# A change to a kernel

A Trainium2 kernel in raw Bass. Each change is traced through the code before it is run; then its result is given, and at the end why.

## The inputs

From the reference program:

~~~python
D_MODEL = 2048
BATCH = 1
SEQ = 256
DEPTH = 1
CHUNK = 64
D_MIX = D_MODEL
HEAD_DIM = 128
D_A = D_MIX // 2
D_B = D_MIX - D_A
H_A = D_A // HEAD_DIM
H_B = D_B // HEAD_DIM
LEFT_CHUNKS = 8
BAND = (LEFT_CHUNKS + 1) * CHUNK
MAX_REL = 128
IDX_H = 16
IDX_D = 64
TOPK_MAX = 256
Q_BLOCK = 128
EPS = 1e-6
SPLIT_SIZES = [D_A, D_A, D_A, D_A, D_B, D_B, D_B, D_B, IDX_H * IDX_D, IDX_D, IDX_H]
D_IN = sum(SPLIT_SIZES)
kernel_name = "hybrid_chunked_relpos_dsa_block"
_drawn_inputs = setup_inputs
def setup_inputs(seed: int = 0) -> dict:
    key = jax.random.key(seed)
    kx, kg, kin, krb, kout, kf = jax.random.split(key, 6)
    x = jax.random.normal(kx, (BATCH, SEQ, D_MODEL), jnp.float32)
    norm_gain = 1.0 + 0.01 * jax.random.normal(kg, (DEPTH, D_MODEL), jnp.float32)
    w_in = jax.random.normal(kin, (DEPTH, D_MODEL, D_IN), jnp.float32) * (D_MODEL ** -0.5)
    rel_bias = 0.5 * jax.random.normal(krb, (DEPTH, H_A, 2 * MAX_REL + 1), jnp.float32)
    w_out = jax.random.normal(kout, (DEPTH, D_MIX, D_MODEL), jnp.float32) * (D_MIX ** -0.5)
    final_gain = 1.0 + 0.01 * jax.random.normal(kf, (D_MODEL,), jnp.float32)
    return {"x": x, "norm_gain": norm_gain, "w_in": w_in, "rel_bias": rel_bias,
            "w_out": w_out, "final_gain": final_gain}
def setup_inputs(seed=0):
    import zlib
    import numpy as np
    out = dict(_drawn_inputs(seed))
    spreads = {}
    factors = {}
    for name, (base, spread) in spreads.items():
        noise = np.random.default_rng([zlib.crc32(name.encode()), seed]).standard_normal(out[name].shape)
        drawn = base * np.exp(spread * noise) if base else spread * noise
        out[name] = __import__('jax').numpy.asarray(drawn.astype(out[name].dtype))
    for name, factor in factors.items():
        out[name] = (out[name] * factor).astype(out[name].dtype)
    return out
~~~

## The kernel

This version passes the check below. Parts that the changes do not touch are left out, as marked.

~~~python
import concourse.bass as bass
from concourse import mybir
from contextlib import ExitStack
P = 128
D = 2048
T = 256
TM = T // P
KT = D // P
CB = 512
HD = 128
HEADS = 8
CHUNK = 64
MAX_REL = 128
IDX_H, IDX_D = 16, 64
TOP = 64
EPS = 1e-6
NARROW = IDX_D + IDX_H
QK_SCALE = HD ** -0.5
IDX_SCALE = IDX_H ** -0.5 * IDX_D ** -0.5
BIG = 1e30
MASKED = -1e30
NOT_ADMITTED = -1e38
TAKEN = -3e38
G_QI, G_QB, G_KB, G_V, G_QKA, G_GATE, G_OUT, G_END = 0, 2, 4, 6, 10, 14, 18, 22
UK = 2
UNITS = KT // UK
RING = 4
AHEAD = RING
def hybrid_block(nc, xT, x, norm_gain, w_blocks, w_narrow, rel_bias, wo_blocks, final_gain, out):
    f32 = mybir.dt.float32
    f32r = mybir.dt.float32r
    ALU = mybir.AluOpType
    ACT = mybir.ActivationFunctionType
    AX = mybir.AxisListType
    ds = bass.ds
    with ExitStack() as ctx:
        def sb(name, shape, dt=f32):
            return ctx.enter_context(nc.sbuf_tensor(name, shape, dt))
        def pb(name, shape):
            return ctx.enter_context(nc.psum_tensor(name, shape, f32))
        def sem(name):
            return ctx.enter_context(nc.semaphore(name))
        w_raw = sb("w_raw", [P, RING, UK * CB])
        w_hi = sb("w_hi", [P, RING, UK, CB], f32r)
        w_lo = sb("w_lo", [P, RING, UK, CB], f32r)
        nw_raw = sb("nw_raw", [P, KT * NARROW])
        nw_hi = sb("nw_hi", [P, KT, NARROW], f32r)
        nw_lo = sb("nw_lo", [P, KT, NARROW], f32r)
        a_hi = sb("a_hi", [P, KT, T], f32r)
        a_lo = sb("a_lo", [P, KT, T], f32r)
        v = sb("v", [P, 4, TM, CB])
        x_nat = v[:, :, :, :].rearrange("p b m c -> p (b m c)").rearrange("p (m d) -> p m d", m=TM)
        o = sb("o", [P, 4, TM, CB])
        z_gain = o[:, :, :, :].rearrange("p b m c -> p (b m c)").rearrange("p (m d) -> p m d", m=TM)
        qk = sb("qk", [P, 8, 2 * T])
        qiT = sb("qiT", [P, 4, 2 * T])
# ... lines 57 to 71 left out
        dist0 = sb("dist0", [P, P])
        bias = sb("bias", [P, HEADS, T])
        bias_ext = sb("bias_ext", [HEADS, 3 * P])
        bias_row = sb("bias_row", [HEADS, 2 * MAX_REL + 1])
        neg_slope = sb("neg_slope", [P, HEADS])
        qscale = sb("qscale", [P, 1])
        ones = sb("ones", [P, 1])
        p1 = sb("p1", [P, 2, T])
        p0 = sb("p0", [P, 2, P])
        pT1 = sb("pT1", [P, 2, 2, P])
        pT0 = sb("pT0", [P, 2, P])
        neg_max = sb("neg_max", [P, 2, 2])
        p_sum = sb("p_sum", [P, 2, 2])
        p_inv = sb("p_inv", [P, 2, 2])
        t_gate = sb("t_gate", [P, TM, CB])
        z = sb("z", [P, TM, CB])
        ident = sb("ident", [P, P])
        gain = sb("gain", [P, KT])
        fgain = sb("fgain", [P, D])
        ssq = sb("ssq", [P, TM])
        rstd = sb("rstd", [P, TM])
        half_rstd = sb("half_rstd", [P, TM])
        zsq = sb("zsq", [P, TM, 4])
        zrstd = sb("zrstd", [P, TM])
        xT_land = qk[:, :, :].rearrange("p c t -> p (c t)").rearrange("p (k t) -> p k t", k=KT)
        acc = pb("acc", [P, 4 * CB])
        aux = [pb(f"aux{i}", [P, CB]) for i in range(4)]
        w_landed = [sem(f"w_landed{s}") for s in range(RING)]
        hi_done = sem("hi_done")
        lo_done = sem("lo_done")
        mm_done = sem("mm_done")
        first_landed = sem("first_landed")
        xT_landed = [sem(f"xT_landed{c}") for c in range(UNITS)]
        nw_landed = sem("nw_landed")
        gain_landed = sem("gain_landed")
        row_landed = sem("row_landed")
        fgain_landed = sem("fgain_landed")
        ext_ready = sem("ext_ready")
        ext_stored = sem("ext_stored")
        bias_landed = sem("bias_landed")
        res_landed = sem("res_landed")
        out_landed = sem("out_landed")
        cleared = sem("cleared")
        patterned = sem("patterned")
        eps_ready = sem("eps_ready")
# ... lines 117 to 123 left out
        ssq_done = sem("ssq_done")
        var_done = sem("var_done")
        std_done = sem("std_done")
        rstd_done = sem("rstd_done")
# ... lines 128 to 137 left out
        isum_done = sem("isum_done")
        isum_step = sem("isum_step")
        top_step = sem("top_step")
        pen_step = sem("pen_step")
        bias_masked = sem("bias_masked")
        scored = sem("scored")
        biased = sem("biased")
        max_done = sem("max_done")
        exp_done = sem("exp_done")
        inv_done = sem("inv_done")
        pt_done = sem("pt_done")
        pv_done = sem("pv_done")
        o_out = sem("o_out")
        tanh_done = sem("tanh_done")
        y_done = sem("y_done")
        ytr_done = sem("ytr_done")
        yhi_done = sem("yhi_done")
        ylo_done = sem("ylo_done")
        zsq_done = sem("zsq_done")
        zg_done = sem("zg_done")
        tail_done = sem("tail_done")
        fin_sum = sem("fin_sum")
        fin_std = sem("fin_std")
        fin_rstd = sem("fin_rstd")
        fin_ready = [sem("fin_ready0"), sem("fin_ready1")]
        bias_dram = nc.dram_tensor("bias_dram", (P, HEADS, T), f32, kind="Internal").ap()
        AUX01_INDEX, AUX01_PAIRS, AUX01_Y = 2, 10, 18
        AUX23_BLOCKS, AUX23_B, AUX23_A, AUX23_Y = 0, 6, 14, 18
        HALF = CHUNK
        def flat(t):
            return t.rearrange("p a b -> p (a b)")
        v_flat = v[:, :, :, :].rearrange("p b m c -> p (b m c)")
        o_flat = o[:, :, :, :].rearrange("p b m c -> p (b m c)")
        qnow_flat = flat(q_now[:, :, :])
        nhi_flat, nlo_flat = flat(nw_hi[:, :, :]), flat(nw_lo[:, :, :])
        ki_hi, ki_lo = nhi_flat[:, 0:2 * T], nlo_flat[:, 0:2 * T]
        qi_hi, qi_lo = nhi_flat[:, 2 * T:4 * T], nlo_flat[:, 2 * T:4 * T]
        sq_sum, sq_x = o_flat[:, 0:UK * T], o_flat[:, UK * T:2 * UK * T]
        PAIR = 2 * HD
        VECTOR_QUARTERS = ((0, 0), (0, 1), (1, 0))
        def place(pair, m):
            return (pair // 2) * (TM * CB) + (pair % 2) * PAIR + m * CB
        block = ctx.enter_context(nc.Block())
        @block.sync
        def _(sp):
            def load(u, src):
                sp.dma_start(w_raw[:, u % RING, :], src).then_inc(w_landed[u % RING], 16)
            sp.dma_start(gain[:, :], norm_gain).then_inc(gain_landed, 16)
            sp.dma_start(xT_land[:, 0, :], xT[:, 0, :]).then_inc(first_landed, 16)
            sp.dma_start(w_raw[:, 0, 0:CB], w_blocks[0, 0, :, 0:CB]).then_inc(first_landed, 16)
            sp.dma_start(xT_land[:, 1, :], xT[:, 1, :]).then_inc(xT_landed[0], 16)
            sp.dma_start(w_raw[:, 0, CB:2 * CB], w_blocks[0, 0, :, CB:2 * CB]).then_inc(w_landed[0], 16)
            for u in range(1, UNITS):
                k = slice(UK * u, UK * u + UK)
                sp.dma_start(xT_land[:, k, :], xT[:, k, :]).then_inc(xT_landed[u], 16)
                if u >= RING:
                    sp.wait_ge(lo_done, u - RING + 1)
                load(u, w_blocks[0, u, :, :])
            sp.dma_start(nw_raw[:, :], w_narrow).then_inc(nw_landed, 16)
            with sp.Fori(1, G_OUT) as g:
                for u in range(UNITS):
                    sp.wait_ge(lo_done, g * UNITS + (u - RING + 1))
                    load(u, w_blocks[ds(g, 1), u, :, :].rearrange("o p c -> (o p) c"))
            with sp.Fori(G_OUT, G_END) as g:
                for u in range(UNITS):
                    sp.wait_ge(lo_done, g * UNITS + (u - RING + 1))
                    load(u, wo_blocks[ds(g - G_OUT, 1), u, :, :].rearrange("o p c -> (o p) c"))
            for n, (m, h) in enumerate(VECTOR_QUARTERS):
                c = slice(h * (D // 2), (h + 1) * (D // 2))
                sp.wait_ge(fin_ready[1], n + 1)
                sp.dma_start(out[m * P:m * P + P, c], z_gain[:, m, c]).then_inc(out_landed, 16)
            sp.wait_ge(out_landed, 64)
        @block.gpsimd
        def _(pool):
            pool.dma_start(bias_row[:, :], rel_bias).then_inc(row_landed, 16)
            nc.gpsimd.memset(ki_bd[:, :, :], 0.0).then_inc(cleared, 1)
            nc.gpsimd.memset(ident[:, :], 0.0).then_inc(cleared, 1)
            nc.gpsimd.memset(ones[:, :], 1.0).then_inc(cleared, 1)
            nc.gpsimd.memset(qscale[:, :], QK_SCALE).then_inc(cleared, 1)
            for h in range(HEADS):
                nc.gpsimd.memset(neg_slope[:, h:h + 1], -(2.0 ** (-8.0 * (h + 1) / HEADS))).then_inc(cleared, 1)
            pool.wait_ge(cleared, 4 + HEADS)
            nc.gpsimd.affine_select(out=ident[:, :], in_=ident[:, :], compare_op=ALU.not_equal, fill=1.0,
                                    base=0, pattern=[[-1, P]], channel_multiplier=1).then_inc(patterned, 1)
            nc.gpsimd.iota(dist[:, :], pattern=[[-1, T]], base=P, channel_multiplier=1,
                           allow_small_or_imprecise_dtypes=True).then_inc(patterned, 1)
            pool.wait_ge(first_landed, 32)
            for u in range(UNITS):
                pool.wait_ge(xT_landed[u], 16)
                x_u = flat(xT_land[:, UK * u:UK * u + UK, :])
                if u == 0:
                    nc.gpsimd.tensor_tensor(sq_sum, x_u, x_u, ALU.mult).then_inc(sq_step, 1)
                    continue
                pool.wait_ge(sq_step, 2 * u - 1)
                nc.gpsimd.tensor_tensor(sq_x, x_u, x_u, ALU.mult).then_inc(sq_step, 1)
                pool.wait_ge(sq_step, 2 * u)
                nc.gpsimd.tensor_tensor(sq_sum, sq_sum, sq_x, ALU.add).then_inc(sq_step, 1)
            def split_q(i):
                pool.wait_ge(aux_read[2], AUX23_BLOCKS + 1 + i // 2)
                pool.wait_ge(aux_read[3], AUX23_BLOCKS + 1 + i // 2)
                chunk = qiT[:, i, :]
                nc.gpsimd.tensor_tensor(qi_hi, chunk, ones[:, :].broadcast_to((P, 2 * T)),
                                        ALU.mult).then_inc(qhi_done, 1)
                pool.wait_ge(qhi_done, i + 1)
                nc.gpsimd.tensor_tensor(qi_lo, chunk, qi_hi.bitcast(f32), ALU.subtract).then_inc(qnow_ready, 1)
# ... lines 243 to 251 left out
            pool.wait_ge(ext_stored, 16)
            pool.dma_start(bias[:, :, :], bias_dram).then_inc(bias_landed, 16)
            pool.dma_start(fgain[:, :], final_gain.partition_broadcast(P)).then_inc(fgain_landed, 16)
            def scaled(chunk):
                nc.gpsimd.tensor_tensor(qnow_flat, flat(qk[:, ds(chunk, 1), :]),
                                        qscale[:, :].broadcast_to((P, 2 * T)), ALU.mult).then_inc(qnow_ready, 1)
            pool.wait_ge(iscored, 2 * 4)
            pool.wait_ge(aux_read[2], AUX23_B)
# ... lines 260 to 272 left out
        def _(pe):
            def mm3(dst, k, m, hi, lo, start, stop):
                t = slice(m * P, m * P + P)
                nc.tensor.matmul(dst, a_hi[:, k, t], hi, start=start, stop=False)
                nc.tensor.matmul(dst, a_hi[:, k, t], lo, start=False, stop=False)
                return nc.tensor.matmul(dst, a_lo[:, k, t], hi, start=False, stop=stop)
            def unit(g, u):
                if u == 0 and not (isinstance(g, int) and g < 2):
                    pe.wait_ge(acc_out[0], g - 1)
                    pe.wait_ge(acc_out[1], g - 1)
                pe.wait_ge(lo_done, g * UNITS + (u + 1))
                for kk in range(UK):
                    k = u * UK + kk
                    for m in range(TM):
                        dst = acc[:, ds((g % 2) * (TM * CB) + m * CB, CB)]
                        last = mm3(dst, k, m, w_hi[:, u % RING, kk, :], w_lo[:, u % RING, kk, :],
                                   k == 0, k == KT - 1)
                last.then_inc(mm_done, 1)
            def transposes(tb, g, used):
                pe.wait_ge(acc_out[0], g + 1)
                pe.wait_ge(acc_out[1], g + 1)
                for half in range(2):
                    if used is not None:
                        pe.wait_ge(aux_read[2 + half], used)
                    for h in range(2):
                        for m in range(TM):
                            c = (2 * half + h) * HD
                            last = nc.tensor.transpose(aux[2 + half][:, h * T + m * P:h * T + m * P + P],
                                                       stage[:, m, c:c + HD], ident[:, :])
                    last.then_inc(tr_done, 1)
# ... lines 303 to 335 left out
            pe.wait_ge(aux_read[0], 1)
            pe.wait_ge(var_done, 1)
            for m in range(TM):
                last = nc.tensor.transpose(aux[1][:, m * P:m * P + NARROW], narrow[:, m * P:m * P + P],
# ... lines 340 to 351 left out
                def index_pair(c):
                    pe.wait_ge(klo_done, 1)
                    pe.wait_ge(qnow_ready, i + 1)
                    pe.wait_ge(aux_read[0], 2 * i + (AUX01_INDEX + c))
                    pe.wait_ge(aux_read[1], 2 * i + (AUX01_INDEX + c))
                    for n, (q, k) in enumerate(((qi_hi, ki_hi), (qi_hi, ki_lo), (qi_lo, ki_hi))):
                        nc.tensor.matmul(aux[0][:, :], q[:, c * T + P:c * T + T], k, start=(n == 0), stop=(n == 2))
                    for n, (q, k) in enumerate(((qi_hi, ki_hi), (qi_hi, ki_lo), (qi_lo, ki_hi))):
                        last = nc.tensor.matmul(aux[1][:, 0:2 * P], q[:, c * T:c * T + P],
                                                k.rearrange("p (h t) -> p h t", h=2)[:, :, 0:P],
                                                start=(n == 0), stop=(n == 2))
                    last.then_inc(iscored, 1)
# ... lines 364 to 378 left out
            def score_pair(pair, k_chunk):
                pe.wait_ge(qnow_ready, pair + 5)
                pe.wait_ge(aux_read[0], pair + AUX01_PAIRS)
                pe.wait_ge(aux_read[1], pair + AUX01_PAIRS)
                for h in range(2):
                    nc.tensor.matmul(aux[0][:, h * T:h * T + T], q_now[:, h, P:T],
                                     flat(qk[:, ds(k_chunk, 1), h * T:h * T + T]), start=True, stop=True)
                for h in range(2):
                    last = nc.tensor.matmul(aux[1][:, h * P:h * P + P], q_now[:, h, 0:P],
                                            flat(qk[:, ds(k_chunk, 1), h * T:h * T + P]), start=True, stop=True)
                last.then_inc(scored, 1)
            def transpose_pair(pair, used2):
                pe.wait_ge(exp_done, pair + 1)
                pe.wait_ge(aux_read[2], used2)
                for h in range(2):
                    for kt in range(TM):
                        c = (2 * h + kt) * P
                        nc.tensor.transpose(aux[2][:, c:c + P], p1[:, h, kt * P:kt * P + P], ident[:, :])
                for h in range(2):
                    last = nc.tensor.transpose(aux[1][:, h * P:h * P + P], p0[:, h, :], ident[:, :])
                last.then_inc(pt_done, 1)
            def value_pair(pair, used2, used3):
# ... lines 401 to 403 left out
                for h in range(2):
                    for kt in range(TM):
                        nc.tensor.matmul(aux[3][:, h * HD:h * HD + HD], pT1[:, h, kt, :],
                                         v_flat[:, ds(place(pair, kt) + h * HD, HD)],
                                         start=(kt == 0), stop=(kt == TM - 1))
                for h in range(2):
                    last = nc.tensor.matmul(aux[3][:, (2 + h) * HD:(3 + h) * HD], pT0[:, h, :],
                                            v_flat[:, ds(place(pair, 0) + h * HD, HD)], start=True, stop=True)
                last.then_inc(pv_done, 1)
            with pe.Fori(0, 4) as i:
# ... lines 414 to 424 left out
                unit(g + 1, 1)
                transposes(None, g, used + 1)
            def gate_block(g, i):
                used = i + AUX23_A
                unit(g, 2)
                pe.wait_ge(aux_read[2], (i // 2) * 2 + (AUX23_B + 6))
                pe.wait_ge(aux_read[3], (i // 2) * 2 + (AUX23_B + 6))
                score_pair(i + 4, i + 4)
                for u in (3, 4, 5):
                    unit(g, u)
                transpose_pair(i + 4, used)
                unit(g, 6)
                value_pair(i + 4, used, used)
                unit(g, 7)
# ... lines 439 to 443 left out
            def y_transposes(q):
                pe.wait_ge(y_done, 2 * (q // 2) + 2)
                if q < 4:
                    pe.wait_ge(aux_read[q], AUX01_Y if q < 2 else AUX23_Y)
                else:
                    pe.wait_ge(ylo_done, q - 3)
                for kk in range(UK):
                    for m in range(TM):
                        c = (q % 2) * PAIR + kk * HD
                        last = nc.tensor.transpose(aux[q % 4][:, kk * T + m * P:kk * T + m * P + P],
                                                   o[:, q // 2, m, c:c + HD], ident[:, :])
                last.then_inc(ytr_done, 1)
            for q in range(4):
                y_transposes(q)
            for u in range(UNITS):
                pe.wait_ge(ylo_done, u + 1)
                unit(G_OUT, u)
                if u < 4:
                    y_transposes(u + 4)
            with pe.Fori(G_OUT + 1, G_END - 1) as g:
                for u in range(UNITS):
                    unit(g, u)
            g = G_END - 1
            for u in range(UNITS - RING):
                unit(g, u)
            for m in range(TM):
                for u in range(UNITS - RING, UNITS):
                    pe.wait_ge(lo_done, g * UNITS + (u + 1))
                    for kk in range(UK):
                        k = u * UK + kk
                        bank = ((g % 2) * TM + m) * CB
                        last = mm3(acc[:, bank:bank + CB], k, m, w_hi[:, u % RING, kk, :], w_lo[:, u % RING, kk, :],
                                   False, k == KT - 1)
                last.then_inc(tail_done, 1)
        @block.scalar
        def _(act):
            def split_hi(g, c):
                u = c % UNITS
                s = u % RING
                act.wait_ge(w_landed[s], g * (16 * UNITS // RING) + 16 * (c // RING + 1))
                if not (isinstance(g, int) and g * UNITS + c < RING):
                    act.wait_ge(mm_done, g * UNITS + (c - RING + 1))
                nc.scalar.activation(flat(w_hi[:, s, :, :]), w_raw[:, s, :], ACT.Copy).then_inc(hi_done, 1)
            def block_out(g, dst, tr=None):
                act.wait_ge(mm_done, g * UNITS + UNITS)
                if tr is not None:
                    act.wait_ge(tr_done, tr)
                nc.scalar.activation(dst, acc[:, ds((g % 2) * (TM * CB), CB)], ACT.Copy,
                                     scale=rstd[:, 0:1]).then_inc(acc_out[0], 1)
            def first_half_out(tb, dst):
                act.wait_ge(tr_done, 2 * tb + 1)
                nc.scalar.activation(dst, aux[2][:, :], ACT.Copy).then_inc(aux_read[2], 1)
            nc.scalar.preload_act_table(ACT.Exp)
            act.wait_ge(gain_landed, 16)
            def a_part(k):
                nc.scalar.activation(a_hi[:, k, :], xT_land[:, k, :], ACT.Copy,
                                     scale=gain[:, k:k + 1]).then_inc(ahi_done, 1)
            act.wait_ge(first_landed, 32)
            a_part(0)
            nc.scalar.activation(w_hi[:, 0, 0, :], w_raw[:, 0, 0:CB], ACT.Copy).then_inc(first_hi, 1)
            act.wait_ge(xT_landed[0], 16)
            a_part(1)
            act.wait_ge(w_landed[0], 16)
            nc.scalar.activation(w_hi[:, 0, 1, :], w_raw[:, 0, CB:2 * CB], ACT.Copy).then_inc(hi_done, 1)
            for u in range(1, UNITS):
                act.wait_ge(xT_landed[u], 16)
                for k in range(UK * u, UK * u + UK):
                    a_part(k)
                split_hi(0, u)
            nc.scalar.preload_act_table(ACT.Sqrt)
            for c in (8, 9, 10):
                split_hi(0, c)
            act.wait_ge(nw_landed, 16)
            nc.scalar.activation(flat(nw_hi[:, :, :]), nw_raw[:, :], ACT.Copy).then_inc(nhi_done, 1)
            act.wait_ge(var_done, 1)
            nc.scalar.activation(rstd[:, :], ssq[:, :], ACT.Sqrt).then_inc(std_done, 1)
            for c in (11, 12):
                split_hi(0, c)
# ... lines 522 to 530 left out
            act.wait_ge(narrow_done, 1)
            nc.scalar.activation(narrow[:, :], aux[0][0:NARROW, 0:T], ACT.Copy).then_inc(aux_read[0], 1)
            split_hi(0, 18)
            act.wait_ge(aux_read[0], 2)
            nc.scalar.activation(ki_hi, flat(ki_bd[:, :, :]), ACT.Copy).then_inc(khi_done, 1)
            split_hi(0, 19)
            block_out(1, stage[:, 0, :], 2)
# ... lines 538 to 542 left out
                def index_relu(c):
                    act.wait_ge(iscored, 2 * i + (c + 1))
                    act.wait_ge(isum_done, 2 * i + (c + 1))
                    nc.scalar.activation(flat(relu1[:, :, :]), aux[0][:, :], ACT.Relu).then_inc(aux_read[0], 1)
                    nc.scalar.activation(flat(relu0[:, :, :]), aux[1][:, 0:2 * P],
                                         ACT.Relu).then_inc(aux_read[1], 1)
# ... lines 549 to 559 left out
            with act.Fori(0, 4) as i:
                g = i + G_V
                for c in range(6, 12):
                    split_hi(g, c)
                block_out(g, v_flat[:, ds(i * (TM * CB), CB)])
                split_hi(g, 12)
                split_hi(g, 13)
            def exps(pair):
                for t, p in enumerate((p1, p0)):
                    act.wait_ge(max_done, 2 * pair + (t + 1))
                    for h in range(2):
                        last = nc.scalar.activation(p[:, h, :], p[:, h, :], ACT.Exp, bias=neg_max[:, t, h:h + 1],
                                                    accum_out=p_sum[:, t, h:h + 1])
                last.then_inc(exp_done, 1)
            def pT0_out(pair):
                act.wait_ge(pt_done, pair + 1)
                nc.scalar.activation(flat(pT0[:, :, :]), aux[1][:, 0:2 * P], ACT.Copy).then_inc(aux_read[1], 1)
            with act.Fori(0, 4) as i:
                g = i + G_QKA
# ... lines 579 to 590 left out
            def gate_block(g, i):
                split_hi(g, 6)
                split_hi(g, 7)
                exps(i + 4)
                split_hi(g, 8)
                split_hi(g, 9)
                pT0_out(i + 4)
                split_hi(g, 10)
            def tanh_gate(g, m):
                act.wait_ge(mm_done, g * UNITS + UNITS)
                nc.scalar.activation(t_gate[:, m, :], acc[:, ds((g % 2) * (TM * CB) + m * CB, CB)], ACT.Tanh,
                                     scale=half_rstd[:, m:m + 1]).then_inc(tanh_done, 1)
            with act.Fori(0, 3) as i:
                g = i + G_GATE
# ... lines 605 to 611 left out
            def y_hi(q):
                act.wait_ge(ytr_done, q + 1)
                nc.scalar.activation(flat(a_hi[:, UK * q:UK * q + UK, :]), aux[q % 4][:, :],
                                     ACT.Copy).then_inc(yhi_done, 1)
            act.wait_ge(mm_done, G_OUT * UNITS)
            y_hi(0)
# ... lines 618 to 621 left out
            y_hi(2)
            y_hi(3)
            for q in range(4, 8):
                y_hi(q)
                split_hi(G_OUT, q)
            nc.scalar.preload_act_table(ACT.Sqrt)
            def square(b, m):
                act.wait_ge(acc_out[m], b + (G_OUT + 1))
                nc.scalar.activation(t_gate[:, m, :], z[:, m, :], ACT.Square,
                                     accum_out=zsq[:, m, ds(b, 1)]).then_inc(zsq_done, 1)
            for c in range(8, 12):
                split_hi(G_OUT, c)
            square(0, 0)
            square(0, 1)
            with act.Fori(1, 3) as b:
                for c in range(4, 12):
                    split_hi(b + G_OUT, c)
                square(b, 0)
                square(b, 1)
            for c in range(4, 8):
                split_hi(G_END - 1, c)
            for m in range(TM):
                square(3, m)
                act.wait_ge(var_done, 2 + m)
                nc.scalar.activation(zrstd[:, m:m + 1], zrstd[:, m:m + 1], ACT.Sqrt).then_inc(fin_std, 1)
            act.wait_ge(fin_rstd, 2)
            nc.scalar.activation(z_gain[:, 1, D // 2:D], z_gain[:, 1, D // 2:D], ACT.Copy,
                                 scale=zrstd[:, 1:2]).then_inc(fin_ready[0], 1)
            act.wait_ge(fin_ready[0], 1)
            act.dma_start(out[P:2 * P, D // 2:D], z_gain[:, 1, D // 2:D]).then_inc(out_landed, 16)
        @block.vector
        def _(dve):
            def split_lo(g, c):
                s = c % RING
                dve.wait_ge(hi_done, g * UNITS + (c + 1))
                nc.vector.tensor_tensor(flat(w_lo[:, s, :, :]), w_raw[:, s, :], flat(w_hi[:, s, :, :]).bitcast(f32),
                                        ALU.subtract).then_inc(lo_done, 1)
            def block_out(g, dst, tr=None):
                dve.wait_ge(mm_done, g * UNITS + UNITS)
                if tr is not None:
                    dve.wait_ge(tr_done, tr)
                nc.vector.tensor_scalar(dst, acc[:, ds((g % 2) * (TM * CB) + CB, CB)], rstd[:, 1:2], None,
                                        ALU.mult).then_inc(acc_out[1], 1)
            def second_half_out(tb, dst):
                dve.wait_ge(tr_done, 2 * tb + 2)
                nc.vector.tensor_copy(dst, aux[3][:, :]).then_inc(aux_read[3], 1)
            dve.wait_ge(row_landed, 16)
            nc.vector.tensor_copy(bias_ext[:, 0:P - 1],
                                  bias_row[:, 2 * MAX_REL:2 * MAX_REL + 1].broadcast_to((HEADS, P - 1))).then_inc(ext_ready, 1)
            nc.vector.tensor_copy(bias_ext[:, P - 1:3 * P], bias_row[:, ::-1]).then_inc(ext_ready, 1)
            dve.wait_ge(gain_landed, 16)
            def a_part(k):
                dve.wait_ge(ahi_done, k + 1)
                nc.vector.scalar_tensor_tensor(a_lo[:, k, :], xT_land[:, k, :], gain[:, k:k + 1],
                                               a_hi[:, k, :].bitcast(f32), ALU.mult,
                                               ALU.subtract).then_inc(alo_done, 1)
            for k in range(UK):
                a_part(k)
                dve.wait_ge((first_hi, hi_done)[k], 1)
                nc.vector.tensor_tensor(w_lo[:, 0, k, :], w_raw[:, 0, k * CB:k * CB + CB],
                                        w_hi[:, 0, k, :].bitcast(f32),
                                        ALU.subtract).then_inc((first_lo, lo_done)[k], 1)
            for u in range(1, UNITS):
# ... lines 685 to 689 left out
            dve.wait_ge(patterned, 2)
            nc.vector.scalar_tensor_tensor(dist[:, :], dist[:, :], -1.0, dist[:, :], ALU.mult,
                                           ALU.max).then_inc(pen_step, 1)
            for c in (8, 9, 10):
                split_lo(0, c)
            dve.wait_ge(ssq_done, 1)
            nc.vector.tensor_scalar(ssq[:, :], aux[1][:, 0:TM], 1.0 / D, EPS, ALU.mult, ALU.add).then_inc(var_done, 1)
            dve.wait_ge(std_done, 1)
            nc.vector.reciprocal(rstd[:, :], rstd[:, :]).then_inc(rstd_done, 1)
            dve.wait_ge(rstd_done, 1)
            nc.vector.tensor_scalar(half_rstd[:, :], rstd[:, :], 0.5, None, ALU.mult).then_inc(rstd_done, 1)
            dve.wait_ge(nhi_done, 1)
            nc.vector.tensor_tensor(flat(nw_lo[:, :, :]), nw_raw[:, :], flat(nw_hi[:, :, :]).bitcast(f32),
# ... lines 703 to 712 left out
            for m in range(TM):
                for h in range(2):
                    nc.vector.tensor_scalar(ki_nat[:, m, h * IDX_D:(h + 1) * IDX_D],
                                            aux[1][:, m * P:m * P + IDX_D], rstd[:, m:m + 1], None, ALU.mult)
                nc.vector.tensor_scalar(w_idx[:, m, :], aux[1][:, m * P + IDX_D:m * P + NARROW], rstd[:, m:m + 1],
                                        IDX_SCALE, ALU.mult, ALU.mult).then_inc(aux_read[1], 1)
            split_lo(0, 18)
            dve.wait_ge(kit_done, 1)
# ... lines 721 to 763 left out
                def top_round(r):
                    pairs = ((iscore1, top1), (iscore0, top0))
                    dve.wait_ge(top_step, 8 * i + (4 * r + 2))
                    nc.vector.memset(carrier[:, :], 0.0)
                    for score, top in pairs:
                        nc.vector.max(top[:, :], score[:, :]).then_inc(top_step, 1)
                    dve.wait_ge(top_step, 8 * i + (4 * r + 4))
                    nc.vector.memset(carrier[:, :], 0.0)
                    for score, top in pairs:
                        nc.vector.match_replace(score[:, :], top[:, :], score[:, :], TAKEN).then_inc(top_step, 1)
# ... lines 774 to 784 left out
            dve.wait_ge(top_step, 34)
            nc.vector.tensor_scalar(dist1[:, :], iscore1[:, :], TAKEN, BIG, ALU.not_equal, ALU.mult).then_inc(pen_step, 1)
            nc.vector.tensor_scalar(dist0[:, :], iscore0[:, :], TAKEN, BIG, ALU.not_equal, ALU.mult).then_inc(pen_step, 1)
            dve.wait_ge(pen_step, 3)
            nc.vector.tensor_tensor(dist1[:, :], dist1[:, :], dist[:, :], ALU.add).then_inc(pen_step, 1)
            nc.vector.tensor_tensor(dist0[:, :], dist0[:, :], dist[:, P:T], ALU.add).then_inc(pen_step, 1)
            dve.wait_ge(bias_landed, 16)
            nc.vector.memset(bias[0:HALF, :, T - CHUNK:T], MASKED).then_inc(bias_masked, 1)
            dve.wait_ge(bias_masked, 1)
            dve.wait_ge(pen_step, 5)
            dve.wait_ge(cleared, 4 + HEADS)
            def maxima(pair):
                for t, p in enumerate((p1, p0)):
                    if t == 0:
                        dve.wait_ge(aux_read[0], pair + (AUX01_PAIRS + 1))
                    else:
                        dve.wait_ge(biased, pair + 1)
                    nc.vector.tensor_reduce(neg_max[:, t, :], p[:, :, :], AX.X, ALU.max,
                                            negate=True).then_inc(max_done, 1)
            def bias_b(pair):
                dve.wait_ge(scored, pair + 1)
                for t, (p, d, bank, n) in enumerate(((p1, dist1, aux[0], T), (p0, dist0, aux[1], P))):
                    for h in range(2):
                        last = nc.vector.scalar_tensor_tensor(p[:, h, :], d[:, :], neg_slope[:, ds(2 * pair + h, 1)],
                                                              bank[:, h * n:h * n + n], ALU.mult, ALU.add)
                    last.then_inc(aux_read[0] if t == 0 else biased, 1)
            def bias_a(i):
                pair = i + 4
                dve.wait_ge(scored, pair + 1)
                nc.vector.tensor_tensor(p1[:, :, :], aux[0][:, :].rearrange("p (h k) -> p h k", h=2),
                                        bias[:, ds(2 * i, 2), :], ALU.add).then_inc(aux_read[0], 1)
                nc.vector.tensor_tensor(p0[:, :, :], aux[1][:, 0:2 * P].rearrange("p (h k) -> p h k", h=2),
                                        bias[:, ds(2 * i, 2), P:T], ALU.add).then_inc(biased, 1)
            def pT1_out(pair):
                dve.wait_ge(exp_done, pair + 1)
                nc.vector.reciprocal(flat(p_inv[:, :, :]), flat(p_sum[:, :, :])).then_inc(inv_done, 1)
                dve.wait_ge(pt_done, pair + 1)
                nc.vector.tensor_copy(pT1[:, :, :, :].rearrange("p h k q -> p (h k q)"),
                                      aux[2][:, :]).then_inc(aux_read[2], 1)
            def outputs(pair):
                dve.wait_ge(pv_done, pair + 1)
                dve.wait_ge(inv_done, pair + 1)
                for t in range(2):
                    last = nc.vector.tensor_tensor(
                        o_flat[:, ds(place(pair, 1 - t), PAIR)].rearrange("p (h d) -> p h d", h=2),
                        aux[3][:, t * PAIR:t * PAIR + PAIR].rearrange("p (h d) -> p h d", h=2),
                        p_inv[:, t, :].unsqueeze(2).broadcast_to((P, 2, HD)), ALU.mult)
                last.then_inc(aux_read[3], 1)
            with dve.Fori(0, 4) as i:
# ... lines 834 to 848 left out
            def gate_block(g, i):
                split_lo(g, 6)
                bias_a(i)
                maxima(i + 4)
                split_lo(g, 7)
                split_lo(g, 8)
                pT1_out(i + 4)
                split_lo(g, 9)
                split_lo(g, 10)
                outputs(i + 4)
            def gated(g, i, m):
                ob = o_flat[:, ds(i * (TM * CB) + m * CB, CB)]
                dve.wait_ge(tanh_done, 2 * i + (m + 1))
                dve.wait_ge(aux_read[3], i + (AUX23_A + 1))
                nc.vector.scalar_tensor_tensor(ob, acc[:, ds((g % 2) * (TM * CB) + m * CB, CB)],
                                               half_rstd[:, m:m + 1], ob, ALU.mult, ALU.mult).then_inc(acc_out[m], 1)
                dve.wait_ge(acc_out[m], g + 1)
                nc.vector.scalar_tensor_tensor(ob, t_gate[:, m, :], 1.0, ob, ALU.add, ALU.mult).then_inc(y_done, 1)
            with dve.Fori(0, 3) as i:
                g = i + G_GATE
                gate_block(g, i)
                split_lo(g, 11)
                for m in range(TM):
                    gated(g, i, m)
                split_lo(g, 12)
                split_lo(g, 13)
            def y_lo(q):
                dve.wait_ge(yhi_done, q + 1)
                nc.vector.tensor_tensor(flat(a_lo[:, UK * q:UK * q + UK, :]), aux[q % 4][:, :],
                                        flat(a_hi[:, UK * q:UK * q + UK, :]).bitcast(f32),
                                        ALU.subtract).then_inc(ylo_done, 1)
            gate_block(G_OUT - 1, 3)
            y_lo(0)
            gated(G_OUT - 1, 3, 0)
            y_lo(1)
            gated(G_OUT - 1, 3, 1)
            split_lo(G_OUT, 3)
            y_lo(2)
            y_lo(3)
            for q in range(4, 8):
                y_lo(q)
                split_lo(G_OUT, q)
            def residual(g, b, tiles=(0, 1)):
                for m in tiles:
                    nc.vector.tensor_tensor(z[:, m, :], acc[:, ds((g % 2) * (TM * CB) + m * CB, CB)],
                                            v_flat[:, ds(m * D + b * CB, CB)], ALU.add).then_inc(acc_out[m], 1)
                for m in tiles:
                    dve.wait_ge(acc_out[m], g + 1)
                    nc.vector.tensor_tensor(o_flat[:, ds(m * D + b * CB, CB)], z[:, m, :], fgain[:, ds(b * CB, CB)],
                                            ALU.mult).then_inc(zg_done, 1)
            for c in range(8, 12):
                split_lo(G_OUT, c)
            dve.wait_ge(res_landed, 16)
            dve.wait_ge(fgain_landed, 16)
            dve.wait_ge(mm_done, G_OUT * UNITS + UNITS)
            residual(G_OUT, 0)
            with dve.Fori(1, 3) as b:
                for c in range(4, 12):
                    split_lo(b + G_OUT, c)
                dve.wait_ge(zsq_done, 2 * b)
                dve.wait_ge(mm_done, b * UNITS + (G_OUT * UNITS + UNITS))
                residual(b + G_OUT, b)
            for c in range(4, 8):
                split_lo(G_END - 1, c)
            dve.wait_ge(zsq_done, 6)
            for m in range(TM):
                dve.wait_ge(tail_done, m + 1)
                residual(G_END - 1, 3, (m,))
                dve.wait_ge(zsq_done, 7 + m)
                nc.vector.tensor_reduce(zrstd[:, m:m + 1], zsq[:, m, :], AX.X, ALU.add).then_inc(fin_sum, 1)
                dve.wait_ge(fin_sum, m + 1)
                nc.vector.tensor_scalar(zrstd[:, m:m + 1], zrstd[:, m:m + 1], 1.0 / D, EPS, ALU.mult,
                                        ALU.add).then_inc(var_done, 1)
                dve.wait_ge(fin_std, m + 1)
                nc.vector.reciprocal(zrstd[:, m:m + 1], zrstd[:, m:m + 1]).then_inc(fin_rstd, 1)
                dve.wait_ge(fin_rstd, m + 1)
                dve.wait_ge(zg_done, 7 + m)
                for h in (h for tile, h in VECTOR_QUARTERS if tile == m):
                    c = slice(h * (D // 2), (h + 1) * (D // 2))
                    nc.vector.tensor_scalar(z_gain[:, m, c], z_gain[:, m, c], zrstd[:, m:m + 1], None,
                                            ALU.mult).then_inc(fin_ready[1], 1)
_OFFSETS = {"qa": 0, "ka": 1024, "va": 2048, "ga": 3072, "qb": 4096, "kb": 5120, "vb": 6144, "gb": 7168, "qi": 8192}
_STREAM = ["qi", "qb", "kb", "vb", "va", "qa", "ka", "gb", "ga"]
def kernel(x, norm_gain, w_in, rel_bias, w_out, final_gain):
    import numpy as np
    import concourse.bacc as bacc
    from concourse.bass_utils import run_bass_kernel_spmd
    x, w_in, w_out = np.asarray(x)[0], np.asarray(w_in)[0], np.asarray(w_out)[0]
    def units(w):
        return w.reshape(UNITS, UK, P, CB).transpose(0, 2, 1, 3).reshape(UNITS, P, UK * CB)
    starts = [_OFFSETS[name] + half * CB for name in _STREAM for half in range(2)]
    narrow = w_in[:, 9216:9216 + NARROW]
    w_out = np.concatenate([w_out[D // 2:], w_out[:D // 2]])
    arrays = {
        "xT": x.T.reshape(KT, P, T).transpose(1, 0, 2),
        "x": x.reshape(TM, P, D).transpose(1, 0, 2),
        "norm_gain": np.asarray(norm_gain)[0].reshape(KT, P).T,
        "w_blocks": np.stack([units(w_in[:, c:c + CB]) for c in starts]),
        "w_narrow": narrow.reshape(KT, P, NARROW).transpose(1, 0, 2).reshape(P, KT * NARROW),
        "rel_bias": np.asarray(rel_bias)[0],
        "wo_blocks": np.stack([units(w_out[:, c:c + CB]) for c in range(0, D, CB)]),
        "final_gain": np.asarray(final_gain),
    }
    arrays = {name: np.ascontiguousarray(a) for name, a in arrays.items()}
    nc = bacc.Bacc("TRN2", target_bir_lowering=False, num_devices=1)
    args = [nc.dram_tensor(name, a.shape, mybir.dt.from_np(a.dtype), kind="ExternalInput").ap()
            for name, a in arrays.items()]
    out = nc.dram_tensor("out", (T, D), mybir.dt.float32, kind="ExternalOutput").ap()
    hybrid_block(nc, *args, out)
    r = run_bass_kernel_spmd(nc, [arrays], core_ids=[0])
    return r.results[0]["out"].reshape(1, T, D)
~~~

## The check

Each version is built for the chip and then run in the instruction-level simulator with its race detector on. The run must end, and the outputs must be finite and agree with the reference within bounds. A version can fail by a data race, a semaphore race, a deadlock, NaN or inf, wrong values, a read of memory that it has not written, or a refusal by the build. The simulator fills memory that was never written with NaN and refuses most reads of bytes that still belong to an earlier tile.

## Change 1, to the kernel above

~~~diff
--- before.py
+++ after.py
@@ -91,7 +91,8 @@
         ssq = sb("ssq", [P, TM])
         rstd = sb("rstd", [P, TM])
         half_rstd = sb("half_rstd", [P, TM])
-        zsq = sb("zsq", [P, TM, 4])
+        zsq = sb("zsq", [P, TM, 5])
+        zpart = sb("zpart", [P, TM])
         zrstd = sb("zrstd", [P, TM])
         xT_land = qk[:, :, :].rearrange("p c t -> p (c t)").rearrange("p (k t) -> p k t", k=KT)
         acc = pb("acc", [P, 4 * CB])
@@ -156,10 +157,13 @@
         zsq_done = sem("zsq_done")
         zg_done = sem("zg_done")
         tail_done = sem("tail_done")
-        fin_sum = sem("fin_sum")
+        z_done = sem("z_done")
+        part_sum = sem("part_sum")
+        part_var = sem("part_var")
         fin_std = sem("fin_std")
         fin_rstd = sem("fin_rstd")
-        fin_ready = [sem("fin_ready0"), sem("fin_ready1")]
+        scalar_scaled = sem("scalar_scaled")
+        vector_scaled = sem("vector_scaled")
         bias_dram = nc.dram_tensor("bias_dram", (P, HEADS, T), f32, kind="Internal").ap()
         AUX01_INDEX, AUX01_PAIRS, AUX01_Y = 2, 10, 18
         AUX23_BLOCKS, AUX23_B, AUX23_A, AUX23_Y = 0, 6, 14, 18
@@ -174,7 +178,9 @@
         qi_hi, qi_lo = nhi_flat[:, 2 * T:4 * T], nlo_flat[:, 2 * T:4 * T]
         sq_sum, sq_x = o_flat[:, 0:UK * T], o_flat[:, UK * T:2 * UK * T]
         PAIR = 2 * HD
-        VECTOR_QUARTERS = ((0, 0), (0, 1), (1, 0))
+        TAIL = ((0, 0, CB), (1, 0, CB // 2), (1, CB // 2, CB // 2))
+        VECTOR_PARTS = ((0, slice(0, D // 2)), (0, slice(D // 2, D)), (1, slice(0, CB)), (1, slice(2 * CB, D)))
+        SCALAR_PART = slice(CB, 2 * CB)
         def place(pair, m):
             return (pair // 2) * (TM * CB) + (pair % 2) * PAIR + m * CB
         block = ctx.enter_context(nc.Block())
@@ -202,11 +208,10 @@
                 for u in range(UNITS):
                     sp.wait_ge(lo_done, g * UNITS + (u - RING + 1))
                     load(u, wo_blocks[ds(g - G_OUT, 1), u, :, :].rearrange("o p c -> (o p) c"))
-            for n, (m, h) in enumerate(VECTOR_QUARTERS):
-                c = slice(h * (D // 2), (h + 1) * (D // 2))
-                sp.wait_ge(fin_ready[1], n + 1)
+            for n, (m, c) in enumerate(VECTOR_PARTS):
+                sp.wait_ge(vector_scaled, n + 1)
                 sp.dma_start(out[m * P:m * P + P, c], z_gain[:, m, c]).then_inc(out_landed, 16)
-            sp.wait_ge(out_landed, 64)
+            sp.wait_ge(out_landed, 16 * (len(VECTOR_PARTS) + 1))
         @block.gpsimd
         def _(pool):
             pool.dma_start(bias_row[:, :], rel_bias).then_inc(row_landed, 16)
@@ -466,14 +471,14 @@
             g = G_END - 1
             for u in range(UNITS - RING):
                 unit(g, u)
-            for m in range(TM):
+            for m, c, n in TAIL:
                 for u in range(UNITS - RING, UNITS):
                     pe.wait_ge(lo_done, g * UNITS + (u + 1))
                     for kk in range(UK):
                         k = u * UK + kk
-                        bank = ((g % 2) * TM + m) * CB
-                        last = mm3(acc[:, bank:bank + CB], k, m, w_hi[:, u % RING, kk, :], w_lo[:, u % RING, kk, :],
-                                   False, k == KT - 1)
+                        first = ((g % 2) * TM + m) * CB + c
+                        last = mm3(acc[:, first:first + n], k, m, w_hi[:, u % RING, kk, c:c + n],
+                                   w_lo[:, u % RING, kk, c:c + n], False, k == KT - 1 and c + n == CB)
                 last.then_inc(tail_done, 1)
         @block.scalar
         def _(act):
@@ -640,15 +645,21 @@
                 square(b, 1)
             for c in range(4, 8):
                 split_hi(G_END - 1, c)
-            for m in range(TM):
-                square(3, m)
-                act.wait_ge(var_done, 2 + m)
-                nc.scalar.activation(zrstd[:, m:m + 1], zrstd[:, m:m + 1], ACT.Sqrt).then_inc(fin_std, 1)
+            for n, (m, c, cols) in enumerate(TAIL):
+                act.wait_ge(z_done, n + 1)
+                nc.scalar.activation(t_gate[:, m, c:c + cols], z[:, m, c:c + cols], ACT.Square,
+                                     accum_out=zsq[:, m, 3 + c // cols:4 + c // cols]).then_inc(zsq_done, 1)
+                if c + cols == CB:
+                    act.wait_ge(zsq_done, 7 + n)
+                    act.wait_ge(part_var, m + 1)
+                    nc.scalar.activation(zrstd[:, m:m + 1], zsq[:, m, 3 + c // cols:4 + c // cols], ACT.Sqrt,
+                                         bias=zpart[:, m:m + 1], scale=1.0 / D).then_inc(fin_std, 1)
             act.wait_ge(fin_rstd, 2)
-            nc.scalar.activation(z_gain[:, 1, D // 2:D], z_gain[:, 1, D // 2:D], ACT.Copy,
-                                 scale=zrstd[:, 1:2]).then_inc(fin_ready[0], 1)
-            act.wait_ge(fin_ready[0], 1)
-            act.dma_start(out[P:2 * P, D // 2:D], z_gain[:, 1, D // 2:D]).then_inc(out_landed, 16)
+            act.wait_ge(zg_done, 6)
+            nc.scalar.activation(z_gain[:, 1, SCALAR_PART], z_gain[:, 1, SCALAR_PART], ACT.Copy,
+                                 scale=zrstd[:, 1:2]).then_inc(scalar_scaled, 1)
+            act.wait_ge(scalar_scaled, 1)
+            act.dma_start(out[P:2 * P, SCALAR_PART], z_gain[:, 1, SCALAR_PART]).then_inc(out_landed, 16)
         @block.vector
         def _(dve):
             def split_lo(g, c):
@@ -888,11 +899,11 @@
             for q in range(4, 8):
                 y_lo(q)
                 split_lo(G_OUT, q)
-            def residual(g, b, tiles=(0, 1)):
-                for m in tiles:
+            def residual(g, b):
+                for m in range(TM):
                     nc.vector.tensor_tensor(z[:, m, :], acc[:, ds((g % 2) * (TM * CB) + m * CB, CB)],
                                             v_flat[:, ds(m * D + b * CB, CB)], ALU.add).then_inc(acc_out[m], 1)
-                for m in tiles:
+                for m in range(TM):
                     dve.wait_ge(acc_out[m], g + 1)
                     nc.vector.tensor_tensor(o_flat[:, ds(m * D + b * CB, CB)], z[:, m, :], fgain[:, ds(b * CB, CB)],
                                             ALU.mult).then_inc(zg_done, 1)
@@ -910,23 +921,32 @@
                 residual(b + G_OUT, b)
             for c in range(4, 8):
                 split_lo(G_END - 1, c)
-            dve.wait_ge(zsq_done, 6)
-            for m in range(TM):
-                dve.wait_ge(tail_done, m + 1)
-                residual(G_END - 1, 3, (m,))
-                dve.wait_ge(zsq_done, 7 + m)
-                nc.vector.tensor_reduce(zrstd[:, m:m + 1], zsq[:, m, :], AX.X, ALU.add).then_inc(fin_sum, 1)
-                dve.wait_ge(fin_sum, m + 1)
-                nc.vector.tensor_scalar(zrstd[:, m:m + 1], zrstd[:, m:m + 1], 1.0 / D, EPS, ALU.mult,
-                                        ALU.add).then_inc(var_done, 1)
+            def partial_variance(m, pieces, squares):
+                dve.wait_ge(zsq_done, squares)
+                nc.vector.tensor_reduce(zpart[:, m:m + 1], zsq[:, m, 0:pieces], AX.X, ALU.add).then_inc(part_sum, 1)
+                dve.wait_ge(part_sum, m + 1)
+                nc.vector.tensor_scalar(zpart[:, m:m + 1], zpart[:, m:m + 1], 1.0 / D, EPS, ALU.mult,
+                                        ALU.add).then_inc(part_var, 1)
+            partial_variance(0, 3, 6)
+            for n, (m, c, cols) in enumerate(TAIL):
+                first = ((G_END - 1) % 2 * TM + m) * CB + c
+                column = 3 * CB + c
+                dve.wait_ge(tail_done, n + 1)
+                nc.vector.tensor_tensor(z[:, m, c:c + cols], acc[:, first:first + cols],
+                                        v_flat[:, m * D + column:m * D + column + cols], ALU.add).then_inc(z_done, 1)
+                dve.wait_ge(z_done, n + 1)
+                nc.vector.tensor_tensor(z_gain[:, m, column:column + cols], z[:, m, c:c + cols],
+                                        fgain[:, column:column + cols], ALU.mult).then_inc(zg_done, 1)
+                if c + cols < CB:
+                    partial_variance(m, 4, 7 + n)
+                    continue
                 dve.wait_ge(fin_std, m + 1)
                 nc.vector.reciprocal(zrstd[:, m:m + 1], zrstd[:, m:m + 1]).then_inc(fin_rstd, 1)
                 dve.wait_ge(fin_rstd, m + 1)
-                dve.wait_ge(zg_done, 7 + m)
-                for h in (h for tile, h in VECTOR_QUARTERS if tile == m):
-                    c = slice(h * (D // 2), (h + 1) * (D // 2))
-                    nc.vector.tensor_scalar(z_gain[:, m, c], z_gain[:, m, c], zrstd[:, m:m + 1], None,
-                                            ALU.mult).then_inc(fin_ready[1], 1)
+                dve.wait_ge(zg_done, 7 + n)
+                for part in (part for tile, part in VECTOR_PARTS if tile == m):
+                    nc.vector.tensor_scalar(z_gain[:, m, part], z_gain[:, m, part], zrstd[:, m:m + 1], None,
+                                            ALU.mult).then_inc(vector_scaled, 1)
 _OFFSETS = {"qa": 0, "ka": 1024, "va": 2048, "ga": 3072, "qb": 4096, "kb": 5120, "vb": 6144, "gb": 7168, "qi": 8192}
 _STREAM = ["qi", "qb", "kb", "vb", "va", "qa", "ka", "gb", "ga"]
 def kernel(x, norm_gain, w_in, rel_bias, w_out, final_gain):
~~~

### Trace

1. The diff, hunk by hunk.
- Hunk 1: `zsq` grows to [P, 2, 5]; new SBUF `zpart` [P, 2].
- Hunk 2: `fin_sum` and `fin_ready` go; `z_done`, `part_sum`, `part_var`, `scalar_scaled`, `vector_scaled` come.
- Hunk 3: `TAIL` = (0,0,512), (1,0,256), (1,256,256); four `VECTOR_PARTS`; `SCALAR_PART` = 512:1024.
- Hunk 4: SP stores four parts on `vector_scaled` and waits for `out_landed` 80.
- Hunk 5: the PE tail runs over `TAIL` into `acc[:, first:first + n]`; `stop` only when `c + n == CB`.
- Hunk 6: ACT squares per piece, takes Sqrt with `bias=zpart`, scales and stores `SCALAR_PART` after `zg_done` 6.
- Hunk 7: `residual` loses `tiles`.
- Hunk 8: DVE gains `partial_variance` and a per-piece tail reading `acc`, writing `z`, `z_gain`, `zpart`, `zrstd`.

2. PE addresses. `acc` is [P, 2048] fp32, 8192 bytes a partition, four banks of 512 columns when it starts on a bank boundary, as the variable name `bank` in the passing code has it. g = 21, g % 2 = 1, so `first = (2 + m) * 512 + c`.
- Piece 0: columns 1024:1536, third bank, `tail_done` becomes 1.
- Piece 1: columns 1536:1792, fourth bank, `tail_done` becomes 2.
- Piece 2: columns 1792:2048, fourth bank, `tail_done` becomes 3.
Each piece runs u = 4..7, kk = 0..1, three matmuls each: 24 matmuls on all 128 partitions. Pieces 1 and 2 share one bank and all four quadrants.

3. Do the split matmuls still accumulate? `unit(21, 0)` at k = 0 writes all 512 columns of both banks with `start=True`, setting the bits of every column. The tail passes `start` False throughout, so each half adds where the bits are set. Ring slots u % 4 = 0..3 hold units 4..7, the last four units, and no later `split_hi` or `split_lo` is printed. The sum over k = 0..15 is complete for each half.

4. What orders PE piece 2 against DVE? PE's only waits inside the loop are `pe.wait_ge(lo_done, g * UNITS + (u + 1))`, values 173..176. Piece 0 already passed them, so for pieces 1 and 2 they are met at once. PE goes from the last matmul of piece 1 directly into the 24 matmuls of piece 2.
DVE at n = 1 executes `dve.wait_ge(tail_done, n + 1)`, value 2, then `tensor_tensor(z[:, m, c:c + cols], acc[:, first:first + cols], ...)` reading columns 1536:1792. Its increment `z_done` is waited on by DVE and ACT only; PE never waits on `z_done`, `zg_done` or `acc_out` in the tail.

5. Could DVE's earlier work hold that read back until `tail_done` is 3? Before n = 1, DVE finishes n = 0: waits on `tail_done` 1, `z_done` 1, `fin_std` 1, `fin_rstd` 1, `zg_done` 7. `fin_std` 1 comes from ACT after `z_done` 1, `zsq_done` 7 and `part_var` 1. None of these derives from `tail_done` 3 or any instruction of piece 2. The chain takes time and may on some schedule outlast piece 2, but no semaphore carries an order. The Trainium skill, "PSUM — Partial Sum Buffer", states that a TensorE write and a VectorE read on one bank and quadrant collide even at disjoint columns, and that guarding must be by bank and quadrant, not by address. The DVE read of 1536:1792 and the PE writes of 1792:2048 are an unordered pair in the fourth bank: a PSUM bank conflict. The old loop read each bank only after its final matmul.

6. A second question at the same read: piece 1 ends with `stop` False (0 + 256 ≠ 512), so the group in that bank is still open when DVE reads. The same page says hardware allows a synchronised read of a partial sum in mid-group and that `last_mm` has no visible effect. Columns 1536:1792 are final at `tail_done` 2, so by that page the open group alone does not make the values wrong.

7. The other bank reads. DVE n = 0 reads the third bank after `tail_done` 1 while PE writes the fourth: different banks. DVE n = 2 reads 1792:2048 after `tail_done` 3, the last PE instruction.

8. `zsq` indices, `3 + c // cols`: n = 0 gives 3, n = 1 gives 3, n = 2 gives 3 + 256 // 256 = 4. `square(b, m)` fills columns 0..2 for both tiles, counting `zsq_done` 1..6; the tail counts 7, 8, 9.
- `partial_variance(0, 3, 6)` reads `zsq[:, 0, 0:3]` after 6. Sqrt at n = 0 reads `zsq[:, 0, 3]` after `zsq_done` 7 and `part_var` 1.
- `partial_variance(1, 4, 8)` reads `zsq[:, 1, 0:4]` after 8. Sqrt at n = 2 reads `zsq[:, 1, 4]` after 9 and `part_var` 2.
- `zsq[:, 0, 4]` is never written and never read.
Sqrt computes sqrt(last / D + partial / D + EPS), the full mean square plus EPS. `bias=zpart[:, m:m + 1]` is an fp32 SBUF pointer operand written before `part_var`.

9. Reuse of `z` and `t_gate`. The removed `dve.wait_ge(zsq_done, 6)` returns inside `partial_variance(0, 3, 6)`, ahead of every tail write of `z`, so the b = 2 squares have read it. The b = 2 gain multiply on DVE also reads `z[:, m]`; it stands earlier in the queue than the `tensor_reduce` whose `part_sum` 1 DVE waits for in `partial_variance(0, 3, 6)`, which implies its completion, and for m = 1 `zg_done` 7 at n = 0 implies it too. `t_gate` writes at n = 1 and n = 2 cover 0:256 and 256:512, disjoint.

10. `z_gain` scaling. `zg_done` is 6 after three `residual` calls, then 7, 8, 9. ACT scales 512:1024 of tile 1, block b = 1, written at `zg_done` 4; `act.wait_ge(zg_done, 6)` covers it, and `fin_rstd` 2 covers `zrstd[:, 1]`. DVE scales tile 0 after `zg_done` 7 and tile 1's 0:512 and 1024:2048 after 9. The three ranges of tile 1 are disjoint and cover 2048 columns.

11. Counts and progress. `vector_scaled` reaches 4; `out_landed` gets 4 × 16 + 16 = 80, the value SP waits for. At n = 1 DVE waits for `zsq_done` 8, which ACT gives after `z_done` 2, already given. At n = 2 `fin_std` 2 needs `z_done` 3 and `part_var` 2, both earlier on DVE. The remaining printed waits on `var_done` ask for 1, still produced. No cycle forms. `index_sum` and `value_pair` are partly left out; the finding rests on printed lines.

12. Weighing. Arithmetic, indices and semaphore counts close. A fault stands: DVE's read of `acc[:, 1536:1792]` after `tail_done` 2 against PE's piece 2 writes into the same bank, with no order on any schedule, though actual overlap in time depends on timing. The forecast is a failure as a data race, a PSUM bank conflict in the tail at n = 1.

Verdict before the run: it fails with a data race (chance of passing: 17 in 100).

### Result

The version failed with a data race.

~~~text
PsumBankConflict: PSUM bank conflict (core 0): DVE READ(acc) and the earlier PE WRITE(acc) both use PSUM bank 3, partitions 0-31, and nothing orders them: the earlier instruction is PE instruction #2469 and engine DVE is only synchronized with PE instructions through #2458.
Prior Instruction I-2106 :  PE Matmult out=[dt.float32@acc_set+1792:[[2048, 128], [1, 256]]] in=[dt.float32r@w_lo_set+1792:[[4096, 128], [1, 256]], dt.float32r@a_hi_set+2944:[[4096, 128], [1, 128]]] start_tensor_calc=False stop_tensor_calc=False tile_size=(128, 128) tile_position=(0, 0) 
Current Instruction I-3622 : DVE TensorTensor wait:S[tail_done]>=2 out=[dt.float32@z_set+512:[[1024, 128], [1, 256]]] in=[dt.float32@acc_set+1536:[[2048, 128], [1, 256]], dt.float32@v_set+3584:[[4096, 128], [1, 256]]] op=AluOpType.add  update:S[z_done]++1
~~~

## Trying a fix

Step 5 found this fault: I-3622, the DVE read at `acc_set+1536` after `tail_done` 2, meets I-2106, a PE write at `acc_set+1792`, in bank 3. The third piece needs its own bank from k = 0; `aux[0]` is idle since `ylo_done` 8.

~~~diff
--- before.py
+++ after.py
@@ -180,4 +180,5 @@
         PAIR = 2 * HD
         TAIL = ((0, 0, CB), (1, 0, CB // 2), (1, CB // 2, CB // 2))
+        TAIL_DST = (acc[:, 2 * CB:3 * CB], acc[:, 3 * CB:3 * CB + CB // 2], aux[0][:, 0:CB // 2])
         VECTOR_PARTS = ((0, slice(0, D // 2)), (0, slice(D // 2, D)), (1, slice(0, CB)), (1, slice(2 * CB, D)))
         SCALAR_PART = slice(CB, 2 * CB)
@@ -470,14 +471,21 @@
                     unit(g, u)
             g = G_END - 1
+            def tail_unit(piece, u):
+                m, c, n = TAIL[piece]
+                pe.wait_ge(lo_done, g * UNITS + (u + 1))
+                for kk in range(UK):
+                    k = u * UK + kk
+                    last = mm3(TAIL_DST[piece], k, m, w_hi[:, u % RING, kk, c:c + n],
+                               w_lo[:, u % RING, kk, c:c + n], k == 0, k == KT - 1)
+                return last
+            pe.wait_ge(acc_out[0], g - 1)
+            pe.wait_ge(acc_out[1], g - 1)
             for u in range(UNITS - RING):
-                unit(g, u)
-            for m, c, n in TAIL:
+                for piece in range(len(TAIL)):
+                    last = tail_unit(piece, u)
+                last.then_inc(mm_done, 1)
+            for piece in range(len(TAIL)):
                 for u in range(UNITS - RING, UNITS):
-                    pe.wait_ge(lo_done, g * UNITS + (u + 1))
-                    for kk in range(UK):
-                        k = u * UK + kk
-                        first = ((g % 2) * TM + m) * CB + c
-                        last = mm3(acc[:, first:first + n], k, m, w_hi[:, u % RING, kk, c:c + n],
-                                   w_lo[:, u % RING, kk, c:c + n], False, k == KT - 1 and c + n == CB)
+                    last = tail_unit(piece, u)
                 last.then_inc(tail_done, 1)
         @block.scalar
@@ -930,8 +938,7 @@
             partial_variance(0, 3, 6)
             for n, (m, c, cols) in enumerate(TAIL):
-                first = ((G_END - 1) % 2 * TM + m) * CB + c
                 column = 3 * CB + c
                 dve.wait_ge(tail_done, n + 1)
-                nc.vector.tensor_tensor(z[:, m, c:c + cols], acc[:, first:first + cols],
+                nc.vector.tensor_tensor(z[:, m, c:c + cols], TAIL_DST[n],
                                         v_flat[:, m * D + column:m * D + column + cols], ALU.add).then_inc(z_done, 1)
                 dve.wait_ge(z_done, n + 1)
~~~

Each tail piece now accumulates in its own bank with its own start and stop, so no DVE read shares a bank with a later PE write. `mm_done` still rises once per early unit and `tail_done` reaches 3. The last `aux[0]` readers precede `ylo_done` 8, which PE waited for. No memory is added. A later fault hidden behind this one, in the new variance or scaling steps, remains a small risk. Chance of passing: 90 in 100.

The patched version passed the check.

The pass confirms that separate banks for the three pieces cure the fault and that the variance and scaling lines hold; the patched version was not run on a chip. The read of the second piece may still overlap the PE work on the third. The price is one more PSUM bank in the tail and 24 more matmuls over units 0 to 3. The cause's "idle since `ylo_done` 8" is late: the last readers of `aux[0]` end with `y_lo(4)`, at `ylo_done` 5.

## Why change 1 failed

The rule that decides the case comes from the Trainium skill, "PSUM — Partial Sum Buffer": a guard goes by bank and quadrant, since two engines collide there even at disjoint columns. Before the change, each `tail_done` increment followed the last matmul into a whole bank, so the same wait was enough.

By that page a chip is harmed when the accesses overlap in time: `PSUM_COLLISION`, status 1004, and wrong data read (not run).

The trace in hindsight. Steps 4 and 5 decided it, and both hold. The message settles step 2's assumption that `acc` starts on a bank boundary, since the accesses 1536:1792 and 1792:2048, together one bank wide, both use bank 3. On the doubt in step 12, its words "nothing orders them" give the missing order as the ground, not an overlap in time. The pass of the patched version bears out steps 8 to 11, whose lines it keeps. It does not test steps 3 and 6: there each piece starts and stops its own group in its own bank, so the shared start and the read in mid-group were not run to the end. No step rested on left-out lines.

To carry over. When a change splits a matmul output into column pieces so that another engine can read one early, compute the PSUM bank of each piece (512 fp32 columns) and check that every PE write into that bank and quadrant is ordered before the read or after it, not only the writes into the columns that are read.
